# A change to a kernel

A Trainium2 kernel in raw Bass. Each change is traced through the code before it is run; then its result is given, and at the end why.

## The inputs

From the reference program:

~~~python
D_MODEL = 2048
BATCH = 1
SEQ = 256
DEPTH = 1
PLE_DIM = 256
ATTN_HEADS = 16
ATTN_KV_HEADS = 4
ATTN_HEAD_DIM = 64
ATTN_GROUP = ATTN_HEADS // ATTN_KV_HEADS
ATTN_Q_WIDTH = ATTN_HEADS * ATTN_HEAD_DIM
ATTN_KV_WIDTH = ATTN_KV_HEADS * ATTN_HEAD_DIM
WINDOW = 128
ATTN_BLOCK = 128
ROPE_THETA = 10000.0
HGRN_WIDTH = D_MODEL // 2
HGRN_EXPAND = 128
HGRN_HEADS = HGRN_WIDTH // HGRN_EXPAND
HGRN_DK = HGRN_EXPAND
HGRN_DV = HGRN_WIDTH // HGRN_HEADS
HGRN_CHUNK = 64
D_FF = ((8 * D_MODEL + 3 * 256 - 1) // (3 * 256)) * 256
RMS_EPS = 1e-6
IN_SIZES = (ATTN_Q_WIDTH, ATTN_KV_WIDTH, ATTN_KV_WIDTH,
            HGRN_HEADS * HGRN_DK, HGRN_HEADS * HGRN_DK, HGRN_HEADS * HGRN_DV, HGRN_HEADS * HGRN_DV,
            D_MODEL, D_MODEL)
IN_WIDTH = sum(IN_SIZES)
DEPTH_2 = 2
D_FOURIER = D_MODEL // 2
FOURIER_GROUPS = 8
FOURIER_GROUP_DIM = D_FOURIER // FOURIER_GROUPS
V_HEAD_DIM = 128
D_ATTN = D_MODEL // 2
N_HEADS = D_ATTN // V_HEAD_DIM
QK_NOPE_DIM = 128
def setup_inputs(seed=0):
    out = dict(first_inputs(seed))
    for name, value in second_inputs(seed + 1).items():
        if name != "x":
            out[name + "_2"] = value
    return out
def setup_inputs(seed=0):
    import zlib
    import numpy as np
    out = dict(_drawn_inputs(seed))
    spreads = {}
    factors = {'attn_sinks': 3.077,
     'hgrn_gnorm': 3.795,
     'g_mix_post': 3.887,
     'g_ffn_pre': 3.934,
     'g_ffn_post': 5.387,
     'g_ple_pre': 8.0,
     'g_ple_post': 5.672,
     'b_ada_2': 8.0,
     'q_norm_2': 8.0,
     'w_q_b_2': 4.884,
     'kv_norm_2': 8.0}
    for name, (base, spread) in spreads.items():
        noise = np.random.default_rng([zlib.crc32(name.encode()), seed]).standard_normal(out[name].shape)
        drawn = base * np.exp(spread * noise) if base else spread * noise
        out[name] = __import__('jax').numpy.asarray(drawn.astype(out[name].dtype))
    for name, factor in factors.items():
        out[name] = (out[name] * factor).astype(out[name].dtype)
    return out
~~~

## The kernel

This version passes the check below. Parts that the changes do not touch are left out, as marked.

~~~python
from collections import deque
from contextlib import ExitStack
from dataclasses import dataclass
import numpy as np
import concourse.bass as bass
from concourse import mybir
F32 = mybir.dt.float32
F32R = mybir.dt.float32r
I32 = mybir.dt.int32
ALU = mybir.AluOpType
ACTF = mybir.ActivationFunctionType
AX = mybir.AxisListType
P = 128
# ... lines 14 to 25 left out
SCL = float(192 ** -0.5)
# ... lines 27 to 47 left out
    half = 32
# ... lines 49 to 128 left out
SLOTS = []
# ... lines 130 to 138 left out
        _b.half = len(SLOTS) - 1
# ... lines 140 to 146 left out
def done(name, n=0):
    return blk(name, n).last
# ... lines 149 to 163 left out
def splits():
    free = deque((("R", i), None, len(UNITS)) for i in range(4))
    place, at = [], {}
    lent = list(LENT)
    for t in range(-1, NS):
# ... lines 169 to 171 left out
        if t >= 0:
            b, u, ms = SLOTS[t]
# ... lines 174 to 178 left out
        at[t] = []
# ... lines 180 to 252 left out
    def up(self, *key, by=1):
        self.n += by
        if self.sure:
            assert self.count[key] == self.n, key
        else:
            assert key not in self.count, key
        self.count[key] = self.n
        return self.sem, by
    def dma(self, *key):
        return self.up(*key, by=16)
    def at(self, *key):
        return self.sem, self.count[key] if self.sure else 0
# ... lines 265 to 284 left out
    def wait_ge(self, sem, v):
        if self.seen.get(id(sem), 0) < v:
            self.i.wait_ge(sem, v)
            self.seen[id(sem)] = v
# ... lines 289 to 292 left out
def start(t, name, *args):
    START.setdefault(t, []).append((name, args))
def timetable():
# ... lines 296 to 311 left out
    for b in range(2):
        start(done("hf", b), "hf", b)
        start(done("hq", b), "hq", b)
        start(done("hv", b), "hv", b)
        start(done("hg", b), "hg", b)
        start(done("hg", 1) + 1 + 2 * b, "hgrn", b)
    for n in range(8):
        start(done("gates", n), "gates", n)
    for n in range(4):
        start(done("wa", n), "wa", n)
        start(done("wh", n), "wh", n)
        if n < 3:
            start(done("wo", n), "wo", n)
# ... lines 325 to 336 left out
    for c in range(11):
        start(max(done("gate", c), f + 14), "gate", c)
        start(done("up", c), "up", c)
    for n in range(12):
        start(done("down", n), "down", n)
# ... lines 342 to 345 left out
    for n in range(4):
        start(done("pproj", n), "pproj", n)
# ... lines 348 to 354 left out
    start(done("pgate", 2), "pgate", 2)
    start(f + 16, "prefetch", 0)
    start(blk("pgate", 3).half, "pg_half")
    for l in range(2):
# ... lines 359 to 375 left out
        for n in range(2):
            start(done(f"u{l}", n), "u", l, n)
            start(done(f"zf{l}", n), "zf", l, n)
            start(done(f"za{l}", n), "za", l, n)
        start(done(f"u{l}", 1), "fourier", l)
        start(done(f"cq{l}"), "cq", l)
        start(done(f"ckv{l}"), "ckv", l)
        for j in range(4):
            start(done(f"qb{l}", j), "qb", l, j)
            start(done(f"kvb{l}", j), "kvb", l, j)
        start(done(f"kvb{l}", 1) + 4, "mla", l, 0)
        start(done(f"kvb{l}", 1) + 7, "mla", l, 1)
        start(done(f"kvb{l}", 3) + 4, "gate_row", l)
        start(done(f"za{l}", 1) + 4, "ln_rows", l)
        for n in range(3):
            start(max(done(f"wo{l}", n), done(f"za{l}", 1) + 6), "wo2", l, n)
        start(blk(f"wo{l}", 3).half, "ln_half", l)
    start(done("za0", 1) + 6, "prefetch", 1)
    ahead(NS, "ln_a", 1, 1)
# ... lines 395 to 397 left out
def program(nc, A, out):
    es = ExitStack()
    with es:
# ... lines 401 to 406 left out
        MOD = sb("mod", [P, 96])
# ... lines 408 to 417 left out
        BANK = [es.enter_context(nc.psum_tensor(f"bank{i}", [P, 512], F32)) for i in range(8)]
        S = Sigs(lambda name: es.enter_context(nc.semaphore(name)))
        OPND = {"H": (HH, HL), "Y": (AH, AL)}
        bank_of = {}
        def kb(off, size):
            return AR[:, off * 256:(off + size) * 256]
        def two(off, size):
            return kb(off, size).rearrange("p (m n) -> p m n", m=2)
        def raw_at(place):
            kind, i = place
            return RAW[:, i, :] if kind == "raw" else kb(i, 4)
        def landed(place):
            return S.get(f"d_{place[0]}{place[1]}")
        def split_at(g):
# ... lines 432 to 435 left out
            ks = slice(4 * i, 4 * i + 4)
# ... lines 437 to 444 left out
        IDN = CST[:, K_ID:K_ID + P]
# ... lines 446 to 453 left out
        LR, NM, LRO = ST[:, 198:200], ST[:, 200:202], ST[:, 202:204]
        SQ2, RQ, RK, VQ = ST[:, 156:158], ST[:, 160:162], ST[:, 162:164], ST[:, 164:166]
        X0 = two(72, 16)
        STK, STB = kb(0, 1)[:, 0:128], kb(0, 1)[:, 128:256]
        POSI, POSF = kb(1, 1)[0:4, 0:128].bitcast(I32), kb(1, 1)[0:4, 128:256]
        STG = kb(2, 1)[0:16, 0:128]
        CT, CX = kb(3, 1)[:, 0:16], kb(4, 1)[:, 0:128]
        LB8, LB1 = kb(13, 1)[:, 0:16].rearrange("p (a c) -> p a c", a=2), kb(13, 1)[:, 16:24]
        RW = kb(14, 2)
        LBR = kb(32, 8).rearrange("p (a n) -> p a n", a=2)
        JUNK = kb(58, 2)
        AQT = kb(56, 8).rearrange("p (b s t) -> p b s t", b=2, s=4)
        AKT = kb(64, 2).rearrange("p (b t) -> p b t", b=2)
# ... lines 467 to 469 left out
        QT, KT, BT = (kb(o, 8).rearrange("p (b m h t) -> p b m h t", b=2, m=2, h=4) for o in (0, 8, 16))
# ... lines 471 to 473 left out
        ADA = [kb(80, 3), kb(83, 3)]
        XR, YR, GR = two(64, 16), two(16, 16), kb(32, 8)
        G_, U_ = [two(0, 4), two(4, 4)], [two(8, 4), two(12, 4)]
        E_, PN = two(40, 16), two(56, 2)
        CS_ = [kb(o, 3)[:, 0:2 * 258].rearrange("p (k n) -> p k n", k=2) for o in (61, 48)]
        CC_ = [kb(o, 1) for o in (60, 52)]
        WF_ = [kb(o, 4).rearrange("p (g n) -> p g n", g=8) for o in (56, 53)]
        AB = kb(80, 8).rearrange("p (m g n) -> p m g n", m=2, g=8)
        TX, TT2 = [two(0, 4), two(4, 4)], [kb(8, 2), kb(10, 2)]
        FY, FZ, CU = two(12, 8), two(29, 8), kb(37, 5)[:, 0:8 * 129].rearrange("p (g n) -> p g n", g=8)
# ... lines 484 to 490 stand in the diff
        TQ2, TK, TP = [two(0, 3), two(3, 3)], two(6, 2), two(86, 2)
        YA = two(37, 8)
        PB = [kb(o, 2).rearrange("p (h k) -> p h k", h=2) for o in (25, 27)]
        PT2 = [kb(84, 2), kb(62, 2)]
        GW, LG, LB = kb(0, 8), kb(32, 8), kb(40, 8)
        Z, DG = two(16, 16), kb(8, 1)[0:16, 0:128]
        xd = A["x"].rearrange("b (m p) d -> p (b m) d", p=P)
        od = out.rearrange("b (m p) d -> p (b m) d", p=P)
        def att_s(half):
            return kb(72 + 8 * half, 4).rearrange("p (h k) -> p h k", h=4)
        def att_p(half):
            return kb(76 + 8 * half, 4)
# ... lines 503 to 505 left out
        def hg_e(b):
            return kb(64 + 4 * b, 4)
        def hg_s(b):
            return kb(72 + 4 * b, 4).rearrange("p (m h t) -> p m h t", m=2, h=4)
        def hg_at(off, m_step, L, l_size):
            return bass.AP(tensor=AR[:, :].tensor, offset=off, ap=[[88 * 256, P], [m_step, 2], [2 * L, 256 // L], [1, l_size]])
        def hg_cut(k, L):
            o = 256 * k
            return hg_at(o, 512 + L, L, L), hg_at(o + L, 512 - L, L, L), hg_at(o + L - 1, 513, L, 1)
        def hg_x(b):
            return kb(80 + 2 * b, 2).rearrange("p (h t) -> p h t", h=4)
        def hg_stat(b, k):
            return ST[:, 56 + 16 * b + 8 * k:56 + 16 * b + 8 * k + 8]
        def mla_stat(half, j, k):
            o = 166 + 12 * half + 6 * (j % 2) + 2 * k
            return ST[:, o:o + 2]
        def pair_of(ph, p):
            hi, lo = OPND[ph[0]]
            return hi[:, 2 * p:2 * p + 2, :], lo[:, 2 * p:2 * p + 2, :]
        BEFORE = {"H2": last_unit("gates", 7), "Y2": last_unit("wh", 3), "H30": last_unit("wo", 3),
                  "H31": last_unit("down", 3), "H32": last_unit("down", 7), "H4": last_unit("down", 7),
                  "Y3": last_unit("up", 10), "Y40": last_unit("pgate", 3), "Y41": last_unit("wo0", 3),
                  "Y50": last_unit("kvb0", 3), "Y51": last_unit("kvb1", 3)}
# ... lines 529 to 596 left out
        def pool(e):
# ... lines 598 to 606 left out
            for s, nm in enumerate(("positions", "positions_2")):
                i.dma_start(POSI[2 * s:2 * s + 2, :], A[nm].rearrange("b (m p) -> (b m) p", p=P)).then_inc(*S.d_col.dma("pos", s))
# ... lines 609 to 661 left out
            def prefetch(l):
# ... lines 663 to 666 left out
                else:
                    e.wait_ge(*S.p_mla.at(0, 1, 3, "o"))
                    e.wait_ge(*S.p_mla.at(0, 0, 3, "o"))
# ... lines 670 to 693 left out
            def ckv(l):
                yield
                e.wait_ge(*S.v_ckv.at(l, "v"))
# ... lines 697 to 704 left out
            def ln_rows(l):
                e.wait_ge(*S.p_op.at(f"Y5{l}", 7))
                e.wait_ge(*S.p_mla.at(l, 1, 3, "o"))
# ... lines 708 to 720 left out
        def pe(e):
            i = e.i
            turn, held = [0], {}
            def bank(key, sig, *k):
                b = 4 + turn[0] % 4
                turn[0] += 1
                if b in held:
                    e.wait_ge(*held[b][0].at(*held[b][1]))
                held[b] = (sig, k)
                bank_of[key] = b
                return BANK[b]
            def mm(o, l, x, start, stop):
                return i.matmul(o, l, x, start=start, stop=stop, skip_group_check=False)
            def tr(o, x, idn=IDN):
                return i.transpose(o, x, idn)
# ... lines 736 to 740 left out
            def t_pair(ph, p, nat):
                four(bank((ph, p), S.v_op, ph, p), nat).then_inc(*S.p_op.up(ph, p))
# ... lines 743 to 747 left out
            def begin():
# ... lines 749 to 751 left out
                tr(bank("gm", S.v_gm)[:, 0:16], STG, CST[0:16, K_ID:K_ID + 16]).then_inc(*S.p_gm.up())
# ... lines 753 to 760 left out
            def unit(t):
                b, u, ms = SLOTS[t]
# ... lines 763 to 801 left out
            def tables():
# ... lines 803 to 809 left out
                tr(bk[:, 256:260], POSF, CST[0:4, K_ID:K_ID + 4]).then_inc(*S.p_tab.up())
            def q(b):
                yield from range(7)
                e.wait_ge(*S.v_rope.at("q", b, 1))
                for s in range(2):
                    four(bank(("q", b, s), S.a_q, b, s), TQ_[b][:, :, s * 256:(s + 1) * 256]).then_inc(*S.p_q.up(b, s))
                    yield
            def kv():
                yield from range(5)
                e.wait_ge(*S.v_rope.at("k", 0, 1))
                four(bank("k", S.a_k), TKV[:, :, 0:256]).then_inc(*S.p_k.up())
            def att(half):
                r0, s, pt = 64 * half, att_s(half), att_p(half)
# ... lines 823 to 864 left out
            def hf(b):
# ... lines 866 to 876 left out
                for s in range(2):
                    four(bank(("hf", b, "k", s), S.a_hf, b, "k", s), TB[:, :, s * 256:(s + 1) * 256]).then_inc(*S.p_hf.up(b, "k", s))
                    yield
            def hq(b):
                yield
                e.wait_ge(*S.a_ev.at(INDEX["hq", b]))
                for s in range(2):
                    four(bank(("hq", b, s), S.a_hq, b, s), TA[:, :, s * 256:(s + 1) * 256]).then_inc(*S.p_hq.up(b, s))
# ... lines 885 to 944 left out
            def up(c):
                yield
                yield
                z = next(z for z, (a, b) in enumerate(FPARTS) if a <= c < b)
                e.wait_ge(*S.v_ev.at(INDEX["up", c]))
                for p in range(2):
                    t_pair(f"H3{z}", 2 * (c - FPARTS[z][0]) + p, U_[c % 2][:, :, p * 256:(p + 1) * 256])
                    yield
# ... lines 953 to 974 left out
            def fourier(l):
# ... lines 976 to 993 left out
                for j in range(4):
                    bk = bank(("four", l, "o", j), S.v_four, l, j)
                    for g in range(2):
                        for m in range(2):
                            t = mm(bk[:, (m * 2 + g) * P:(m * 2 + g + 1) * P], CU[:, 2 * j + g, m:m + P], AB[:, m, 2 * j + g, :], True, True)
# ... lines 999 to 1007 left out
            def ckv(l):
# ... lines 1009 to 1012 left out
                e.wait_ge(*S.v_ckv.at(l, "r"))
                bk = bank(("kr", l), S.a_kr, l)
                for m in range(2):
                    t = tr(bk[:, m * P:(m + 1) * P], TS[:, m, 128:256])
# ... lines 1017 to 1025 left out
            def za(l, n):
# ... lines 1027 to 1030 left out
                for p in range(2 * n, 2 * n + 2):
                    t_pair(f"Y5{l}", 4 + p, YA[:, :, p * 256:(p + 1) * 256])
                    yield
            def qb(l, j):
# ... lines 1035 to 1038 left out
                bk = bank(("qn", l, j), S.a_qb, l, j, "n")
                for h in range(2):
                    for m in range(2):
                        t = tr(bk[:, h * 256 + m * P:h * 256 + (m + 1) * P], v[:, m, h, 0:P])
# ... lines 1043 to 1046 left out
                bk = bank(("qr", l, j), S.a_qb, l, j, "r")
                for m in range(2):
                    t = tr(bk[:, m * P:(m + 1) * P], TP[:, m, 0:P])
                t.then_inc(*S.p_qb.up(l, j, "r"))
            def kvb(l, j):
                yield
                yield
                e.wait_ge(*S.a_ev.at(INDEX[f"kvb{l}", j]))
                bk = bank(("kn", l, j), S.a_kvb, l, j)
                for h in range(2):
                    for m in range(2):
                        t = tr(bk[:, h * 256 + m * P:h * 256 + (m + 1) * P], TK[:, m, h * P:(h + 1) * P])
                t.then_inc(*S.p_kvb.up(l, j))
            def mla(l, half):
                pt = PT2[half]
                ms = slice(half * P, (half + 1) * P)
                for j in range(4):
                    e.wait_ge(*S.a_qb.at(l, j, "r"))
                    e.wait_ge(*S.a_kvb.at(l, j))
# ... lines 1066 to 1074 stand in the diff
                    yield
                    e.wait_ge(*S.a_mla.at(l, half, j))
                    bk = bank(("mt", l, half, j), S.v_mla, l, half, j, "c")
                    for z in range(2):
                        for k in range(2):
                            t = tr(bk[:, (2 * z + k) * P:(2 * z + k + 1) * P], PB[half][:, z, k * P:(k + 1) * P])
                    t.then_inc(*S.p_mla.up(l, half, j, "t"))
                    yield
                    yield
                    e.wait_ge(*S.v_mla.at(l, half, j, "c"))
                    bk = bank(("mo", l, half, j), S.v_mla, l, half, j, "o")
                    for z in range(2):
                        for k in range(2):
                            h = 2 * j + z
                            t = mm(bk[:, z * P:(z + 1) * P], pt[:, (2 * z + k) * P:(2 * z + k + 1) * P],
                                   VN[:, k, h * P:(h + 1) * P], k == 0, k == 1)
                    t.then_inc(*S.p_mla.up(l, half, j, "o"))
                    yield
            def gate_row(l):
                bk = bank(("dg", l), S.a_dg, l)
                e.wait_ge(*S.v_mod.at(l, "s"))
                tr(bk[0:16, 0:P], MOD[:, 48 * l + 32:48 * l + 48]).then_inc(*S.p_dg.up(l))
                yield
            drive("pe", lambda t: unit(t) if t >= 0 else None, dict(
                begin=begin, keep=keep, x_pair=x_pair, tables=tables, q=q, kv=kv, att=att, att_t=att_t, hf=hf, hq=hq,
                hgrn=hgrn, wh=wh, mod=mod, res_pair=res_pair, up=up, pn_t=pn_t, mix=mix, h_pair=h_pair, fourier=fourier,
                cq=cq, ckv=ckv, zf=zf, za=za, qb=qb, kvb=kvb, mla=mla, gate_row=gate_row))
        def act(e):
            i = e.i
            def f(o, x, fn, scale=1.0, bias=None, accum=None):
                k = {}
                if bias is not None:
                    k["bias"] = bias
                if accum is not None:
                    k["accum_out"] = accum
                return i.activation(o, x, fn, scale=scale, **k)
            def copy(o, x, scale=1.0):
                return f(o, x, ACTF.Copy, scale=scale)
# ... lines 1113 to 1117 left out
            def high(t):
                for n in ITEMS_AT[t]:
                    it = ITEMS[n]
                    if it.unit >= 0:
# ... lines 1122 to 1126 left out
                        copy(split_at(g)[0][:, 0:w], raw_at(it.place)[:, 0:w]).then_inc(*S.a_hi.up(g))
            def split(ph, p, scale=None):
# ... lines 1129 to 1132 left out
                ps = BANK[bank_of[ph, p]][:, :].rearrange("p (k t) -> p k t", k=2)
                if scale is None:
                    copy(hi, ps).then_inc(*S.a_op.up(ph, p))
                else:
                    copy(hi[:, 0, :], ps[:, 0, :], scale=scale[0])
                    copy(hi[:, 1, :], ps[:, 1, :], scale=scale[1]).then_inc(*S.a_op.up(ph, p))
# ... lines 1139 to 1143 left out
            def xstats():
                loads = (S.d_xb, S.d_x1, S.d_x2, S.d_x3)
                for c in range(4):
                    e.wait_ge(*loads[c].at())
                    for m in range(2):
                        x = f(JUNK, X0[:, m, c * 512:(c + 1) * 512], ACTF.Square, accum=SS[:, m, c:c + 1])
# ... lines 1150 to 1152 left out
            def tables():
                yield
                e.wait_ge(*S.v_tab.at("cols"))
                f(CCOL[:, :], CCOL[:, :], ACTF.Silu).then_inc(*S.a_tab.up("c"))
                yield
                for s in range(2):
                    yield
                    for q in range(2):
# ... lines 1161 to 1164 left out
                        f(ROPE[:, s, q, :, :].rearrange("p m n -> p (m n)"), RW[:, 128:192], ACTF.Sin).then_inc(*S.a_tab.up(s, q))
                    yield
            def q(b):
# ... lines 1168 to 1173 left out
                for s in range(2):
                    e.wait_ge(*S.p_q.at(b, s))
                    copy(AQT[:, b, 2 * s:2 * s + 2, :].rearrange("p s t -> p (s t)"), BANK[bank_of["q", b, s]][:, :]).then_inc(*S.a_q.up(b, s))
                    yield
            def kv():
# ... lines 1179 to 1186 left out
                copy(AKT.rearrange("p b t -> p (b t)"), BANK[bank_of["k"]][:, :]).then_inc(*S.a_k.up())
            def att(half):
                s, pt = att_s(half), att_p(half)
                for kvb in range(2):
                    for n in range(2):
                        nk = 256 if n else 128
                        nm, e1, sm = (att_stat(half, k) for k in (1, 2, 3))
# ... lines 1194 to 1197 left out
                        f(e1, e1, ACTF.Exp).then_inc(*S.a_att.up(half, kvb, n, "e"))
# ... lines 1199 to 1201 left out
                        copy(pt[:, 0:512], BANK[bank_of["t", half, kvb, n, 0]][:, :]).then_inc(*S.a_att.up(half, kvb, n, "c", 0))
# ... lines 1203 to 1209 left out
            def lb():
                yield
                e.wait_ge(*S.v_lb.at("sub"))
                f(LB8, LB8, ACTF.Exp).then_inc(*S.a_lb.up())
            def hf(b):
# ... lines 1215 to 1229 left out
                f(TA[:, 1, :], TA[:, 1, :], ACTF.Ln).then_inc(*S.a_hf.up(b, "ln"))
                yield from range(4)
                for s in range(2):
# ... lines 1233 to 1235 left out
                    copy(KT[:, b, :, 2 * s:2 * s + 2, :],
                         BANK[bank_of["hf", b, "k", s]][:, :].rearrange("p (h m t) -> p m h t", h=2, m=2)).then_inc(*S.a_hf.up(b, "k", s))
                    yield
            def hq(b):
# ... lines 1240 to 1245 left out
                for s in range(2):
                    e.wait_ge(*S.p_hq.at(b, s))
                    copy(QT[:, b, :, 2 * s:2 * s + 2, :],
                         BANK[bank_of["hq", b, s]][:, :].rearrange("p (h m t) -> p m h t", h=2, m=2), scale=float(128 ** -0.5)).then_inc(*S.a_hq.up(b, s))
# ... lines 1250 to 1264 left out
            def hgrn(b):
                E, x = hg_e(b), hg_x(b)
                for n in range(8):
                    e.wait_ge(*S.v_hgrn.at(b, n, "s"))
                    f(E, E, ACTF.Exp).then_inc(*S.a_hgrn.up(b, n))
# ... lines 1270 to 1272 left out
                    if n == 0:
                        e.wait_ge(*S.p_hgrn.at(b, 0))
                        e.wait_ge(*S.p_att.at(1, 1, 1, "o"))
                        copy(x.rearrange("p h t -> p (h t)"), BANK[bank_of["hg", b, 0]][:, :]).then_inc(*S.a_hgrn.up(b, "x"))
# ... lines 1277 to 1281 left out
                for m in range(2):
                    e.wait_ge(*S.p_hgrn.at(b, "o", m))
                    copy(O[:, m, :], BANK[bank_of["hgo", b, m]][:, :]).then_inc(*S.a_hgrn.up(b, "o", m))
# ... lines 1285 to 1311 left out
            def square(o, x, accum, sig, *key):
                if before_sq:
                    e.wait_ge(*before_sq[0].at(*before_sq[1]))
                f(o, x, ACTF.Square, accum=accum).then_inc(*sig.up(*key))
# ... lines 1316 to 1349 left out
            def up(c):
                yield
                yield
                z = next(z for z, (a, b) in enumerate(FPARTS) if a <= c < b)
                for p in range(2):
                    split(f"H3{z}", 2 * (c - FPARTS[z][0]) + p)
                    yield
# ... lines 1357 to 1394 left out
            def pg_a(m):
# ... lines 1396 to 1401 left out
                f(G, acc(z, m), ACTF.Sigmoid, scale=R1[:, m:m + 1]).then_inc(*(S.a_ev.up(z) if m else S.a_evh.up(z)))
# ... lines 1403 to 1413 left out
            def mix(l):
                for g in range(2):
# ... lines 1416 to 1419 left out
                    copy(AB[:, 0, g::2, :], ps)
                    copy(AB[:, 1, g::2, :], ps, scale=CST[:, K_SG + g:K_SG + g + 1]).then_inc(*S.a_mix.up(l, g))
            def norm(l, n):
                if n == 0:
                    e.wait_ge(*S.v_pre.at(l, "nm"))
                if n > 1:
                    e.wait_ge(*S.p_op.at(f"H5{l}", 2 * n - 3))
                f(TX[n % 2][:, 0, :], XR[:, 0, n * 512:(n + 1) * 512], ACTF.Identity, scale=LR[:, 0:1],
                  bias=NM[:, 0:1]).then_inc(*S.a_norm.up(l, n))
            def h_pair(l, p):
# ... lines 1430 to 1435 left out
                scale = [MOD[:, k + 16 + z:k + 17 + z] for z in range(2)]
                bias = [MOD[:, k + z:k + z + 1] for z in range(2)]
                e.wait_ge(*S.v_mod.at(l, "s"))
                if p < 2:
                    ps = BANK[bank_of[ph, p]][:, :].rearrange("p (k t) -> p k t", k=2)
                    f(hi[:, 0, :], ps[:, 0, :], ACTF.Identity, scale=scale[0], bias=bias[0])
                    f(hi[:, 1, :], ps[:, 1, :], ACTF.Identity, scale=scale[1], bias=bias[1]).then_inc(*S.a_op.up(ph, p))
                else:
                    T = TT2[p % 2].rearrange("p (k t) -> p k t", k=2)
                    e.wait_ge(*S.v_op.at(ph, p - 2))
                    f(T[:, 1, :], BANK[bank_of[ph, p, 1]][:, 0:256], ACTF.Identity, scale=scale[1], bias=bias[1]).then_inc(*S.a_aff.up(l, p))
                    e.wait_ge(*S.a_aff.at(l, p))
                    e.wait_ge(*S.v_aff.at(l, p))
                    copy(hi, T).then_inc(*S.a_op.up(ph, p))
            def u(l, n):
                z = ended(f"u{l}", n)
                for m in range(2):
                    x = copy(FY[:, m, n * 512:(n + 1) * 512], acc(z, m))
                x.then_inc(*S.a_ev.up(z))
                yield
            def fourier(l):
# ... lines 1457 to 1459 left out
                copy(NB, BANK[bank_of["ny", l]][0:8, 0:129]).then_inc(*S.a_ny.up(l))
                for j in range(4):
                    e.wait_ge(*S.p_four.at(l, j))
                    ps = BANK[bank_of["four", l, j]][:, :].rearrange("p (s n) -> p s n", s=2)
                    copy(CU[0:64, 2 * j:2 * j + 2, :], ps[0:64, :, 0:129])
                    copy(CU[64:P, 2 * j:2 * j + 2, :], ps[64:P, ::-1, 0:129]).then_inc(*S.a_four.up(l, j))
                    yield
            def cq(l):
                z = ended(f"cq{l}")
                e.wait_ge(*S.p_op.at(f"H5{l}", 7))
                for m in range(2):
                    copy(TQ[:, m, :], acc(z, m))
# ... lines 1472 to 1479 left out
            def ckv(l):
                z = ended(f"ckv{l}")
                e.wait_ge(*S.v_cq.at(l))
                for m in range(2):
                    copy(TRK[:, m, 0:320], acc(z, m, 320))
                for m in range(2):
                    square(JUNK[:, 0:256], acc(z, m, 256), SQ2[:, m:m + 1], S.a_ev if m else S.a_sq, *((z,) if m else ("ckv", l)))
                yield
                c = COL[f"kv{l}"]
# ... lines 1489 to 1498 stand in the diff
                if n:
                    e.wait_ge(*S.v_z.at(l, "f", 0))
                for m in range(2):
                    x = f(ZT[:, m, :], acc(z, m), ACTF.Silu)
# ... lines 1503 to 1509 left out
            def za(l, n):
                z = ended(f"za{l}", n)
                e.wait_ge(*S.v_z.at(l, "a" if n else "f", 0 if n else 1))
                for m in range(2):
                    x = f(ZT[:, m, :], acc(z, m), ACTF.Silu)
# ... lines 1515 to 1521 left out
            def qb(l, j):
# ... lines 1523 to 1528 left out
                for m in range(2):
                    x = copy(TQ2[j % 2][:, m, :], acc(z, m, 384), scale=RQ[:, m:m + 1])
# ... lines 1531 to 1534 left out
                copy(QN[:, 2 * j:2 * j + 2, :].rearrange("p h t -> p (h t)"), BANK[bank_of["qn", l, j]][:, :]).then_inc(*S.a_qb.up(l, j, "n"))
# ... lines 1536 to 1538 left out
                copy(QR[:, j, :], BANK[bank_of["qr", l, j]][:, 0:256]).then_inc(*S.a_qb.up(l, j, "r"))
            def kvb(l, j):
# ... lines 1541 to 1545 left out
                for m in range(2):
                    v = BANK[2 * (z % 2) + m][:, :].rearrange("p (h s n) -> p h s n", h=2, s=2)
                    copy(TK[:, m, :].rearrange("p (h n) -> p h n", h=2), v[:, :, 0, :], scale=RK[:, m:m + 1])
                    x = copy(VN[:, m, 256 * j:256 * (j + 1)].rearrange("p (h n) -> p h n", h=2), v[:, :, 1, :], scale=RK[:, m:m + 1])
                x.then_inc(*S.a_ev.up(z))
                yield
                yield
                e.wait_ge(*S.p_kvb.at(l, j))
                copy(KN[:, 2 * j:2 * j + 2, :].rearrange("p h t -> p (h t)"), BANK[bank_of["kn", l, j]][:, :]).then_inc(*S.a_kvb.up(l, j))
            def mla(l, half):
                for j in range(4):
                    yield
                    nm, sm = mla_stat(half, j, 0), mla_stat(half, j, 1)
                    e.wait_ge(*S.v_mla.at(l, half, j, "nm"))
                    ps = BANK[bank_of["ms", l, half, j]][:, :].rearrange("p (h k) -> p h k", h=2)
                    for z in range(2):
                        x = f(PB[half][:, z, :], ps[:, z, :], ACTF.Exp, scale=SCL, bias=nm[:, z:z + 1], accum=sm[:, z:z + 1])
                    x.then_inc(*S.a_mla.up(l, half, j))
                    yield
                    yield
                    yield
                    yield
                    yield
            def gate_row(l):
                e.wait_ge(*S.p_dg.at(l))
                e.wait_ge(*S.p_qb.at(l, 3, "r"))
                copy(DG, BANK[bank_of["dg", l]][0:16, 0:P]).then_inc(*S.a_dg.up(l))
# ... lines 1573 to 1592 left out
            drive("act", high, dict(
# ... lines 1594 to 1597 left out
                ckv=ckv, zf=zf, za=za, qb=qb, kvb=kvb, mla=mla, gate_row=gate_row, wo2=wo2, ln_half=ln_half, ln_a=ln_a,
                ln_b=ln_b))
        def dve(e):
            i = e.i
            def tt(o, a, b, op):
                return i.tensor_tensor(o, a, b, op)
            def ts(o, a, s1, s2, op0, op1=None):
                return i.tensor_scalar(o, a, s1, s2, op0) if op1 is None else i.tensor_scalar(o, a, s1, s2, op0, op1)
            def stt(o, a, s, b, op0, op1, accum=None):
                if accum is None:
                    return i.scalar_tensor_tensor(out=o, in0=a, scalar=s, in1=b, op0=op0, op1=op1)
                return i.scalar_tensor_tensor(out=o, in0=a, scalar=s, in1=b, op0=op0, op1=op1, accum_out=accum)
# ... lines 1610 to 1639 left out
            def split(ph, p, scale=None):
# ... lines 1641 to 1645 left out
                else:
                    stt(lo[:, 0, :], ps[:, 0, :], scale[0], hi[:, 0, :].bitcast(F32), ALU.mult, ALU.subtract)
                    stt(lo[:, 1, :], ps[:, 1, :], scale[1], hi[:, 1, :].bitcast(F32), ALU.mult, ALU.subtract).then_inc(*S.v_op.up(ph, p))
# ... lines 1649 to 1728 left out
            def att(half):
                s, pt = att_s(half), att_p(half)
                mx, nm, e1, sm, rs = (att_stat(half, k) for k in range(5))
                for kvb in range(2):
                    h0 = 4 * (2 * kvb + half)
                    for n in range(2):
# ... lines 1735 to 1754 left out
                        tt(e1, SINK[:, h0:h0 + 4], nm, ALU.add).then_inc(*S.v_att.up(*key, "d"))
# ... lines 1756 to 1761 left out
                        if n:
                            e.wait_ge(*S.p_att.at(*key, "t", 1))
                            i.tensor_copy(pt[:, 512:1024], BANK[bank_of[("t", *key, 1)]][:, :]).then_inc(*S.v_att.up(*key, "c", 1))
# ... lines 1765 to 1769 left out
                        tt(ON[:, n, h0 * 64:(h0 + 4) * 64].rearrange("p (g d) -> p g d", g=4),
                           BANK[bank_of[("o", *key)]][:, 0:256].rearrange("p (g d) -> p g d", g=4),
                           rs.unsqueeze(2).to_broadcast([P, 4, 64]), ALU.mult).then_inc(*S.v_att.up(*key, "o"))
# ... lines 1773 to 1787 left out
            def hf(b):
# ... lines 1789 to 1799 left out
                for s in range(2):
                    e.wait_ge(*S.p_hf.at(b, "c", s))
                    i.tensor_copy(BT[:, b, :, 2 * s:2 * s + 2, :],
                                  BANK[bank_of["hf", b, "c", s]][:, :].rearrange("p (h m t) -> p m h t", h=2, m=2)).then_inc(*S.v_hf.up(b, "c", s))
                    yield
            def hgrn(b):
# ... lines 1806 to 1849 left out
                for g in range(2):
                    e.wait_ge(*S.p_hgrn.at(b, "d", g))
                    i.copy_predicated(s[:, :, 2 * g:2 * g + 2, :], IDN.bitcast(I32).unsqueeze(1).unsqueeze(1).to_broadcast([P, 2, 2, P]),
                                      BANK[bank_of["hgd", b, g]][:, :].rearrange("p (m h t) -> p m h t", m=2, h=2)).then_inc(*S.v_hgrn.up(b, "d", g))
# ... lines 1854 to 1958 left out
            def up(c):
                z = ended("up", c)
                e.wait_ge(*S.a_ev.at(INDEX["gate", c]))
                part = next(z for z, (a, b) in enumerate(FPARTS) if a <= c < b)
                if c > 1:
                    k = c - 2
                    old = next(z for z, (a, b) in enumerate(FPARTS) if a <= k < b)
                    e.wait_ge(*S.p_op.at(f"H3{old}", 2 * (k - FPARTS[old][0]) + 1))
                for m in range(2):
                    x = stt(U_[c % 2][:, m, :], acc(z, m), R1[:, m:m + 1], G_[c % 2][:, m, :], ALU.mult, ALU.mult)
                x.then_inc(*S.v_ev.up(z))
                yield
                yield
                for p in range(2):
                    split(f"H3{part}", 2 * (c - FPARTS[part][0]) + p)
                    yield
# ... lines 1975 to 2022 left out
            def pg_b(m, n):
                cs = slice(n * 512, (n + 1) * 512)
# ... lines 2025 to 2033 left out
            def pre(l):
# ... lines 2035 to 2040 left out
                then(stt(NM, MV[:, :, 0], -1.0, LR, ALU.mult, ALU.mult), S.v_pre, l, "nm")
# ... lines 2042 to 2046 left out
            def h_pair(l, p):
# ... lines 2048 to 2055 left out
                for z in range(2 if p < 2 else 1):
                    ps = BANK[bank_of[ph, p]][:, 256 * z:256 * z + 256] if p < 2 else BANK[bank_of[ph, p, 0]][:, 0:256]
# ... lines 2058 to 2073 left out
            def fourier(l):
                yield from range(8)
                for j in range(4):
                    e.wait_ge(*S.p_four.at(l, "o", j))
                    i.tensor_copy(FY[:, :, j * 256:(j + 1) * 256],
                                  BANK[bank_of["four", l, "o", j]][:, :].rearrange("p (m n) -> p m n", m=2)).then_inc(*S.v_four.up(l, j))
# ... lines 2080 to 2088 left out
                    c = COL[f"q{l}"] + 2 * p
                    split(f"Y4{l}", 4 + p, [COLS[:, c:c + 1], COLS[:, c + 1:c + 2]])
                    yield
            def ckv(l):
# ... lines 2093 to 2100 stand in the diff
                yield
                sn = [ROPE[:, 1, 0, m, :] for m in range(2)]
                cs = [ROPE[:, 1, 1, m, :].unsqueeze(1).to_broadcast([P, 2, 32]) for m in range(2)]
                for m in range(2):
# ... lines 2105 to 2109 left out
                then(x, S.v_ckv, l, "m")
# ... lines 2111 to 2117 left out
                x.then_inc(*S.v_ckv.up(l, "r"))
# ... lines 2119 to 2131 left out
            def za(l, n):
                yield
                e.wait_ge(*S.a_ev.at(INDEX[f"za{l}", n]))
                e.wait_ge(*S.v_mla.at(l, 1, 2 * n + 1, "o"))
                e.wait_ge(*S.v_mla.at(l, 0, 2 * n + 1, "o"))
                for m in range(2):
                    o = YA[:, m, n * 512:(n + 1) * 512]
# ... lines 2139 to 2145 left out
            def qb(l, j):
# ... lines 2147 to 2160 left out
                        x = tt(b[:, :, z, :], src[:, :, 1 - z, :], sn, ALU.mult)
                    ab.append((a, b))
                then(x, S.v_qb, l, j, "m")
                for a, b in ab:
                    tt(a[:, :, 0, :], a[:, :, 0, :], b[:, :, 0, :], ALU.subtract)
                    x = tt(a[:, :, 1, :], a[:, :, 1, :], b[:, :, 1, :], ALU.add)
                x.then_inc(*S.v_qb.up(l, j))
            def mla(l, half):
                for j in range(4):
                    key = (l, half, j)
                    nm, sm, rs = (mla_stat(half, j, k) for k in range(3))
                    e.wait_ge(*S.p_mla.at(*key, "s"))
                    ps = BANK[bank_of[("ms", *key)]][:, :].rearrange("p (h k) -> p h k", h=2)
                    then(red(nm, ps, ALU.max, negate=True), S.v_mla, *key, "mx")
                    ts(nm, nm, SCL, None, ALU.mult).then_inc(*S.v_mla.up(*key, "nm"))
                    yield
                    yield
                    e.wait_ge(*S.a_mla.at(*key))
                    then(i.reciprocal(rs, sm), S.v_mla, *key, "rs")
                    yield
                    e.wait_ge(*S.p_mla.at(*key, "t"))
                    i.tensor_copy(PT2[half], BANK[bank_of[("mt", *key)]][:, :]).then_inc(*S.v_mla.up(*key, "c"))
                    yield
                    yield
                    e.wait_ge(*S.p_mla.at(*key, "o"))
                    tt(YA[:, half, j * 256:(j + 1) * 256].rearrange("p (h n) -> p h n", h=2),
                       BANK[bank_of[("mo", *key)]][:, 0:256].rearrange("p (h n) -> p h n", h=2),
                       rs.unsqueeze(2).to_broadcast([P, 2, P]), ALU.mult).then_inc(*S.v_mla.up(*key, "o"))
                    yield
            def z_block(l, n, m, sig, *key):
                cs = slice(n * 512, (n + 1) * 512)
                e.wait_ge(*S.d_gw.at(l))
                then(tt(Z[:, m, cs], acc(INDEX[f"wo{l}", n], m), GW[:, cs], ALU.mult), sig, *key)
                stt(Z[:, m, cs], XR[:, m, cs], ALPHA, Z[:, m, cs], ALU.mult, ALU.add,
# ... lines 2195 to 2215 left out
            def ln_b(l, m, n):
                c = slice(n * 512, (n + 1) * 512)
# ... lines 2218 to 2226 left out
            drive("dve", low, dict(
# ... lines 2228 to 2231 left out
                mla=mla, wo2=wo2, ln_half=ln_half, ln_a=ln_a, ln_b=ln_b))
        for engine in (pe, act, dve, pool, sp):
# ... lines 2234 to 2273 left out
~~~

## The check

Each version is built for the chip and then run in the instruction-level simulator with its race detector on. The run must end, and the outputs must be finite and agree with the reference within bounds. A version can fail by a data race, a semaphore race, a deadlock, NaN or inf, wrong values, a read of memory that it has not written, or a refusal by the build. The simulator fills memory that was never written with NaN and refuses most reads of bytes that still belong to an earlier tile.

## Change 1, to the kernel above

~~~diff
--- before.py
+++ after.py
@@ -484,7 +484,7 @@
         NB = kb(45, 1)[0:8, 0:129]
         QN = kb(29, 8).rearrange("p (h t) -> p h t", h=8)
         QR = kb(20, 4).rearrange("p (h t) -> p h t", h=4)
-        KR = [kb(24, 1), kb(11, 1)]
+        KR = kb(24, 1)
         VN, ZT = two(54, 8), two(80, 4)
         TQ, TRK, TS = two(0, 4), two(4, 4), two(8, 4)
         KN = kb(45, 8).rearrange("p (h t) -> p h t", h=8)
@@ -1066,9 +1066,12 @@
                     e.wait_ge(*S.a_kr.at(l))
                     bk = bank(("ms", l, half, j), S.a_mla, l, half, j)
                     for z in range(2):
-                        o = bk[:, z * 256:(z + 1) * 256]
-                        mm(o, QN[:, 2 * j + z, ms], KN[:, 2 * j + z, :], True, False)
-                        t = mm(o, QR[:, j, ms], KR[z], False, True)
+                        o, rs = bk[:, z * 256:(z + 1) * 256], slice(64 * z, 64 * z + 64)
+                        if z == 0:
+                            mm(o, QN[:, 2 * j, ms], KN[:, 2 * j, :], True, False)
+                        t = mm(o, QR[rs, j, ms], KR[rs, :], z == 1, z == 0)
+                        if z == 1:
+                            t = mm(o, QN[:, 2 * j + 1, ms], KN[:, 2 * j + 1, :], False, True)
                     t.then_inc(*S.p_mla.up(l, half, j, "s"))
                     yield
                     yield
@@ -1489,10 +1492,7 @@
                 split(f"Y4{l}", 6, [COLS[:, c:c + 1], COLS[:, c + 1:c + 2]])
                 yield from range(3)
                 e.wait_ge(*S.p_kr.at(l))
-                e.wait_ge(*S.v_ckv.at(l, "z"))
-                ps = BANK[bank_of["kr", l]]
-                copy(KR[0][0:64, :], ps[0:64, 0:256])
-                copy(KR[1][64:P, :], ps[64:P, 0:256]).then_inc(*S.a_kr.up(l))
+                copy(KR, BANK[bank_of["kr", l]][:, 0:256]).then_inc(*S.a_kr.up(l))
             def zf(l, n):
                 z = ended(f"zf{l}", n)
                 e.wait_ge(*S.p_four.at(l, "o", 3))
@@ -2093,8 +2093,6 @@
                 e.wait_ge(*S.a_ev.at(INDEX[f"ckv{l}", 0]))
                 e.wait_ge(*S.g_cq.at(l))
                 rms2(256, S.v_ckv, l, "v")
-                i.memset(KR[0][64:P, :], 0.0)
-                i.memset(KR[1][0:64, :], 0.0).then_inc(*S.v_ckv.up(l, "z"))
                 yield
                 c = COL[f"kv{l}"]
                 split(f"Y4{l}", 6, [COLS[:, c:c + 1], COLS[:, c + 1:c + 2]])
~~~

### Trace

1. The diff, hunk by hunk.
- Hunk 1: `KR` goes from two buffers, `kb(24, 1)` and `kb(11, 1)`, to one, `kb(24, 1)`, shape [128, 256].
- Hunk 2 (PE `mla`): the rope matmul contracts over 64 partitions, `QR[rs, j, ms]` against `KR[rs, :]`. For z = 1 the rope matmul now comes first with start True. Touched: the bank of `("ms", l, half, j)`, `QN`, `KN`, `QR`, `KR`, `S.p_mla`.
- Hunk 3 (ACT `ckv`): the wait on `S.v_ckv.at(l, "z")` goes, and two half copies become one copy of `BANK[bank_of["kr", l]][:, 0:256]` into `KR`, which increments `S.a_kr`.
- Hunk 4 (DVE `ckv`): both memsets go, with the increment `S.v_ckv.up(l, "z")`.

2. Who writes `KR` before its first read? `kb(24, 1)` is `AR[:, 6144:6400]`. PE fills columns 0:128 and 128:256 of the bank on all 128 partitions with `tr(bk[:, m * P:(m + 1) * P], TS[:, m, 128:256])`. ACT copies them after `e.wait_ge(*S.p_kr.at(l))`. PE reads after `e.wait_ge(*S.a_kr.at(l))`. Every byte read is written, and the read is ordered behind the copy.

3. Are the values the same? Before, head z = 0 met `KR[0]`, holding bank rows 0:64 over zeros. Head z = 1 met `KR[1]`, holding zeros over bank rows 64:128. The zeros removed the other half of `QR[:, j, ms]`. Now z = 0 uses rows 0:64 of both operands and z = 1 uses rows 64:128 of both. The sums are identical, with the zero terms dropped.

4. The removed waits. `Sigs.up` counts per key, so `"m"` and `"r"` on `S.v_ckv` are renumbered by themselves, and no printed line still asks for `"z"`. The `"z"` wait also put the ACT copy behind earlier DVE work. PE waits on `S.v_ckv.at(l, "r")` before the transposes, DVE raises `"r"` later in `ckv` than it raised `"z"`, and ACT waits on `S.p_kr`. That chain carries the old ordering. The copy now writes rows 64:128 of `kb(24, 1)`, which DVE zeroed before, and it does so later on the same chain. `kb(11, 1)` overlapped `TS = two(8, 4)` and is no longer touched as `KR`. No `yield` was removed, so the timetable is unchanged.

5. Operand legality. For z = 1, lhsT `QR[64:128, j, ms]` is [64, 128] and rhs `KR[64:128, :]` is [64, 256]. Both start at partition 64. The output starts at PSUM partition 0 and is 256 fp32 columns, inside one bank. The Trainium skill, page "TensorE: Matmul & The Clock Gate", requires the row position to match the operands' start partition at 0, 32, 64 or 96, and 64 qualifies. Dtypes are those of `AR` views, as before.

6. The matmul sequence for l = 0, half = 0, j = 0, with `ms` = 0:128 and one bank b in 4..7:
- A: columns 0:256, `QN[:, 0, ms]` × `KN[:, 0, :]`, rows 0:128, start True, stop False.
- B: columns 0:256, `QR[0:64, 0, ms]` × `KR[0:64, :]`, start `z == 1` False, stop `z == 0` True.
- C: columns 256:512, `QR[64:128, 0, ms]` × `KR[64:128, :]`, start True, stop False.
- D: columns 256:512, `QN[:, 1, ms]` × `KN[:, 1, :]`, rows 0:128, start False, stop True, and this carries the increment `"s"`.
For j = 2 the heads are 4 and 5 with `QR[:, 2, ms]`. For j = 3 they are 6 and 7 with `QR[:, 3, ms]`, inside the 8 heads of `QN` and the 4 entries of `QR`. The pattern repeats for half = 1 with `ms` = 128:256.

7. Written-bits in program order. A clears the bank's bits and writes 0:256. B adds there. C clears the bits of the whole bank, after group 0 has had its last matmul, and writes 256:512. D finds its columns set by C and adds. Both groups open with start and close with stop, one after the other. In strict sequence the numbers are right.

8. Does anything keep B and C apart? They are neighbours on the PE queue. B uses array rows 0:64 and C uses rows 64:128, so they are different row tiles of the same 64-row tiling. Both write bank b on all 128 partitions, so every quadrant is shared, although the columns differ. The same TensorE page says that matmuls in distinct row groups run concurrently, starting a few nanoseconds apart, and only start and end in program order. The Trainium skill, page "PSUM — Partial Sum Buffer", says that different row tiles cannot access one bank at the same time, that software must synchronise them, and that such a pair raises the collision error at four or more fp32 columns per matmul. Here each writes 256 columns.

9. Search for a closing line between B and C. The loop body holds no `wait_ge`. B carries no increment, because `t` is overwritten and only the last `t` gets `then_inc(*S.p_mla.up(l, half, j, "s"))`. The wait inside `bank()` runs once, before A. No full-row matmul stands between them: A precedes B and D follows C, so the reorder for z = 1 makes the two half-row matmuls adjacent. In the passing version all four matmuls used rows 0:128, and queue order was enough. Nothing orders B's accumulate against C's write. C also clears the written-bits of the bank while B may still depend on them to add onto A's sum. This pair is issued on every trip, first at l = 0, half = 0, j = 0.

10. The remaining places. D completes last in program order, so `"s"` still covers all four matmuls for DVE's `red` and, through `"nm"`, for ACT's `Exp`. For l = 1 the copy overwrites `KR` after layer 0's readers through the same `p_kr` chain as in the passing code's copy of `KR[0][0:64, :]`. The lines of `four`, `drive` and the middle of PE `ckv` are left out.

11. Weighing. Initialisation, values, semaphore counts and operand shapes all close (steps 2 to 7). One fault stands: two unsynchronised TensorE writes from different row tiles into one PSUM bank and quadrant, B then C. It arises from the instruction sequence itself on every schedule, in the first `mla` trip of layer 0. Wrong values from cleared bits would be only a consequence of that overlap and rank below it. The forecast is a PSUM bank conflict reported as a data race.

Verdict before the run: it fails with a data race (chance of passing: 22 in 100).

### Result

The version failed with a data race.

~~~text
PsumBankConflict: PSUM bank conflict (core 0): PE WRITE(bank7) and the earlier PE WRITE(bank7) both use PSUM bank 7, partitions 0-31, and nothing orders them: the earlier instruction is PE instruction #7585 and engine PE is only synchronized with PE instructions through #7525. PSUM collision: two Tensor Engine matmuls from different row tiles (stationary operands at SBUF partitions 0 and 64, tiling mode 64x128) write the same PSUM bank quadrant (partitions 0-127 and 0-127) without ordering. The PE array runs different row tiles of one tiling mode concurrently; on trn2 this is NRT error 1004 (PSUM_COLLISION) at 4 or more fp32 columns per matmul and silently wrong sums at 1-2 columns.
Prior Instruction I-17730 :  PE Matmult out=[dt.float32@bank7_set:[[512, 128], [1, 256]]] in=[dt.float32@arena_set+6144:[[22528, 64], [1, 256]], dt.float32@arena_set+5120:[[22528, 64], [1, 128]]] start_tensor_calc=False stop_tensor_calc=True tile_size=(64, 128) tile_position=(0, 0) 
Current Instruction I-17731 :  PE Matmult out=[dt.float32@bank7_set+256:[[512, 128], [1, 256]]] in=[dt.float32@arena_set+1447936:[[22528, 64], [1, 256]], dt.float32@arena_set+1446912:[[22528, 64], [1, 128]]] start_tensor_calc=True stop_tensor_calc=False tile_size=(64, 128) tile_position=(64, 0) 
~~~

## Trying a fix

Steps 8 and 9 found this fault. The prior instruction I-17730 reads 6144 and 5120, `KR` and `QR` at partition 0: B. The current I-17731 reads 1447936 and 1446912, each 64 * 22528 further: C. Both write bank7. A repair can make C wait until B has completed.

~~~diff
--- before.py
+++ after.py
@@ -1071,4 +1071,7 @@
                             mm(o, QN[:, 2 * j, ms], KN[:, 2 * j, :], True, False)
                         t = mm(o, QR[rs, j, ms], KR[rs, :], z == 1, z == 0)
+                        if z == 0:
+                            t.then_inc(*S.p_mla.up(l, half, j, "b"))
+                            e.wait_ge(*S.p_mla.at(l, half, j, "b"))
                         if z == 1:
                             t = mm(o, QN[:, 2 * j + 1, ms], KN[:, 2 * j + 1, :], False, True)
~~~

B now raises `p_mla` and PE waits for that count before C, so the two row tiles cannot overlap on any trip. The key "b" gives 16 more increments; `Sigs` renumbers "s", "t" and "o", and PE alone raises them. The wait needs only B, so it cannot deadlock. The remaining risk is D, the full-row matmul after C in the same bank, but the message names row tiles of one tiling mode, and D runs at 128 rows where C runs at 64. Chance of passing: 88 in 100.

The patched version passed the check.

The run confirms that a completion wait between B and C removes the conflict; the patched version was not run on a chip. It cures the fault and keeps every hunk of the change. It gives up the overlap of B with C, and PE issues nothing more until B has completed. "The wait needs only B" is loose: the running count also takes in earlier `p_mla` increments, and those printed come earlier on PE. No other printed place needs mending.

## Why change 1 failed

The rule comes from the Trainium skill, page "PSUM — Partial Sum Buffer": different row tiles of one tiling mode must not write one bank and quadrant unsynchronised. In the earlier kernel the zeroed halves of `KR[z]` kept every matmul of the trip at 128 rows, so there was one row tile and queue order was enough.

The fault is real on a chip too: the page reports error 1004 from four fp32 columns per matmul (not run here).

The trace in hindsight. Step 4 words one reason wrongly: `up` does not count per key but adds to one running `self.n` and records that value under each key, which is why the later keys renumber themselves. Steps 8 and 9 decided it, and both hold. That l = 0 is likely, since the message names no layer. Step 9's further risk, C clearing written-bits under B, was not tested alone; in the patched version C is issued only after B has completed, so the clear comes after B's add. Step 10's claim on the layer 1 overwrite of `KR` rested on left-out lines, and so did part of the wait chain in step 4.

To carry over. When a change narrows matmul operands to partition slices such as 0:64 and 64:128, list the PSUM bank and quadrants that each row tile writes. Where two row tiles of one tiling mode would write one bank and quadrant, give them separate banks or put a wait for the first one's completion between them, even on disjoint columns.
